# A change to a kernel

A Trainium2 kernel in raw Bass. Each change is traced through the code before it is run; then its result is given, and at the end why.

## The inputs

From the reference program:

~~~python
D_MODEL = 1024
BATCH = 1
SEQ = 256
DEPTH = 2
DEC_BATCH = 8
DEC_SEQ = 1
PAST_LEN = 1024
PAGE_SIZE = 128
HEAD_DIM = 64
MOBA_HEADS = 8
NSA_HEADS = 8
NSA_KV_HEADS = 2
NSA_GROUP = NSA_HEADS // NSA_KV_HEADS
ATTN_HEADS = MOBA_HEADS + NSA_HEADS
MOBA_BLOCK = 256
MOBA_TOPK = 3
CMP_BLOCK = 32
CMP_HIDDEN = 2 * HEAD_DIM
SEL_BLOCK = 64
SEL_TOPK = 16
WINDOW = 512
WIN_QBLOCK = 128
Q_CHUNK = 16
NUM_BUCKETS = 32
MAX_DISTANCE = 128
S5_GROUP_CH = 16
S5_GROUPS = D_MODEL // S5_GROUP_CH
S5_STATE = 64
DT_MIN = 0.001
DT_MAX = 0.1
D_FF = 4 * D_MODEL
N_ATTN_LAYERS = (DEPTH + 1) // 2
N_SSM_LAYERS = DEPTH // 2
MOBA_W = MOBA_HEADS * HEAD_DIM
NSA_Q_W = NSA_HEADS * HEAD_DIM
NSA_KV_W = NSA_KV_HEADS * HEAD_DIM
IN_COLS = 3 * MOBA_W + NSA_Q_W + 6 * NSA_KV_W + 3 * NSA_HEADS
SCALE = HEAD_DIM ** -0.5
EPS = 1e-6
kernel_name = "moba_nsa_s5_hybrid_step"
~~~

The reference program's inputs, by name, type and shape:

~~~text
x_prompt: float32 [1, 256, 1024]
x_sample: float32 [8, 1, 1024]
cache_moba_kv: float32 [1, 80, 128, 2, 8, 64]
cache_nsa_kv: float32 [1, 80, 128, 4, 2, 64]
state_nsa_win: float32 [1, 8, 512, 2, 2, 64]
state_s5: float32 [1, 8, 2, 64, 64]
page_table: int32 [8, 8]
c_prompt: float32 [1, 1024]
c_sample: float32 [8, 1024]
rel_bias: float32 [32, 16]
attn_norm_g: float32 [1, 1024]
attn_ada_w: float32 [1, 1024, 3072]
attn_ada_b: float32 [1, 3072]
attn_w_in: float32 [1, 1024, 2840]
attn_qk_g: float32 [1, 6, 64]
nsa_cmp_pos: float32 [1, 2, 32, 64]
nsa_cmp_w1: float32 [1, 2, 2048, 128]
nsa_cmp_w2: float32 [1, 2, 128, 64]
attn_w_out: float32 [1, 1024, 1024]
ssm_norm_g: float32 [1, 1024]
ssm_ada_w: float32 [1, 1024, 3072]
ssm_ada_b: float32 [1, 3072]
s5_a_re: float32 [1, 64, 64]
s5_a_im: float32 [1, 64, 64]
s5_log_dt: float32 [1, 64]
s5_b_re: float32 [1, 64, 64, 16]
s5_b_im: float32 [1, 64, 64, 16]
s5_c_re: float32 [1, 64, 16, 64]
s5_c_im: float32 [1, 64, 16, 64]
s5_d: float32 [1, 1024]
s5_w_glu: float32 [1, 1024, 2048]
mlp_norm_g: float32 [2, 1024]
mlp_ada_w: float32 [2, 1024, 3072]
mlp_ada_b: float32 [2, 3072]
mlp_w1: float32 [2, 1024, 4096]
mlp_w2: float32 [2, 4096, 1024]
~~~

## The kernel

This version passes the check below. Parts that the changes do not touch are left out, as marked.

~~~python
from contextlib import ExitStack
import concourse.bass as bass
from concourse import mybir
F32 = mybir.dt.float32
I32 = mybir.dt.int32
ALU = mybir.AluOpType
ACT = mybir.ActivationFunctionType
AX = mybir.AxisListType.X
DS = bass.DynSlice
P = 128
D = 1024
KC = D // P
TP, TS = 256, 8
T = TP + TS
PAST, PAGE = 1024, 128
PAGES = PAST // PAGE
POOL = 80
HD = 64
MOBA_H, NSA_H, KVH, GRP = 8, 8, 2, 4
IN_COLS = 2840
MQ, MK, MV, NQ, KCMP, VCMP, KSEL, VSEL, KWIN, VWIN, GATE = 0, 512, 1024, 1536, 2048, 2176, 2304, 2432, 2560, 2688, 2816
SCALE = HD ** -0.5
EPS = 1e-6
NEG = -1e30
CMP = 32
SEG = 128
NT = 32
LAG = 4
STEPS = TP // LAG
ARENA = 28672
EARLY = (0, 0, 0, 4, 8, 12, 16)
SMALL, S5_LOADS = 14, 12
OH_TZ, OH_PG, OH_CS, OH_OWN, OH_CP, OH_ALL = 0, 384, 1408, 1536, 1544, 3592
C_ID, C_MB, C_G, C_DM, C_AM, C_NI, C_MC, C_OM, C_GT, C_JM, C_SL, C_ALL = 0, 128, 130, 138, 146, 150, 154, 162, 226, 290, 294, 303
TWO_PI_A, TWO_PI_B, TWO_PI_C = 6.28125, 0.0019350051879882812, 3.019916050561733e-07
ROUND = 12582912.0
def at(ap, *dims):
    return bass.AP(tensor=ap.tensor, offset=ap.offset, ap=[list(ap.ap[0])] + [list(d) for d in dims])
SLOTS = 4
# ... lines 40 to 46 stand in the diff
    return 16 * (seq // SLOTS + 1)
def mlp_full(n):
    return sum(32 if PANEL["glu"] <= m < PANEL["w1_1"] else 16 for m in range(n % SLOTS, n + 1, SLOTS))
def mlp_done(n):
# ... lines 51 to 59 stand in the diff
    def __init__(self, sem):
        self.small_loaded = sem("small_loaded")
        self.x_loaded = sem("x_loaded")
        self.s5_rows_loaded = sem("s5_rows_loaded")
        self.s5_loaded = sem("s5_loaded")
        self.ones_made = sem("ones_made")
        self.tz_stored = sem("tz_stored")
        self.bias_back = sem("bias_back")
        self.mm_done = sem("mm_done")
        self.small_tr = sem("small_tr")
        self.small_ev = sem("small_ev")
        self.bias_mm = sem("bias_mm")
        self.bias_ev = sem("bias_ev")
        self.csil_ready = sem("csil_ready")
        self.c_tr = sem("c_tr")
        self.c_ev = sem("c_ev")
        self.x_tr = sem("x_tr")
        self.x_ev = sem("x_ev")
        self.sq_ready = sem("sq_ready")
        self.ssq_ready = sem("ssq_ready")
        self.rt_ready = sem("rt_ready")
        self.h_mul = sem("h_mul")
        self.h_ready = sem("h_ready")
        self.hs_ready = sem("hs_ready")
        self.mods_ready = sem("mods_ready")
        self.x_ready = sem("x_ready")
        self.z_ev = sem("z_ev")
        self.zs_normed = sem("zs_normed")
        self.z_normed = sem("z_normed")
        self.gates_ready = sem("gates_ready")
        self.z_stored = sem("z_stored")
        self.q_bc = sem("q_bc")
        self.q_bc_ev = sem("q_bc_ev")
        self.qk_tr = sem("qk_tr")
        self.qk_ev = sem("qk_ev")
        self.scored = sem("scored")
        self.moba_scored = sem("moba_scored")
        self.zdup_ready = sem("zdup_ready")
        self.cmp_tr = sem("cmp_tr")
        self.cmp_ev = sem("cmp_ev")
        self.cmp_odd = sem("cmp_odd")
        self.gelu_ev = sem("gelu_ev")
        self.pb_mm = sem("pb_mm")
        self.pb_ev = sem("pb_ev")
        self.cmp2_mm = sem("cmp2_mm")
        self.kc_ss = sem("kc_ss")
        self.kc_std = sem("kc_std")
        self.kdup_ready = sem("kdup_ready")
        self.kcp_tr = sem("kcp_tr")
        self.kcp_ev = sem("kcp_ev")
        self.gate_sum = sem("gate_sum")
        self.mx_in = sem("mx_in")
        self.mx_tr = sem("mx_tr")
        self.mx_diag = sem("mx_diag")
        self.mx_bc = sem("mx_bc")
        self.log_ready = sem("log_ready")
        self.p_exp = sem("p_exp")
        self.p_ready = sem("p_ready")
        self.l_done = sem("l_done")
        self.pv_done = sem("pv_done")
        self.osum_ready = sem("osum_ready")
        self.osum_mm = sem("osum_mm")
        self.oTs_ready = sem("oTs_ready")
        self.cp_mm = sem("cp_mm")
        self.cp_log = sem("cp_log")
        self.cp_exp = sem("cp_exp")
        self.cp_ready = sem("cp_ready")
        self.cp_tr = sem("cp_tr")
        self.cp_tev = sem("cp_tev")
        self.pr_s = sem("pr_s")
        self.pr_log = sem("pr_log")
        self.pr_exp = sem("pr_exp")
        self.pr_p = sem("pr_p")
        self.pr_tr = sem("pr_tr")
        self.pr_tev = sem("pr_tev")
        self.pr_pv = sem("pr_pv")
        self.pr_oev = sem("pr_oev")
# ... lines 137 to 173 left out
        self.c_loaded = sem("c_loaded")
# ... lines 175 to 188 left out
def program(nc, I, O):
    scratch = nc.dram_tensor("toeplitz_rows", [16, 384], F32).ap()
    with ExitStack() as ctx:
        def sb(name, shape, dt=F32):
            return ctx.enter_context(nc.sbuf_tensor("sb_" + name, shape, dt))
        def sem(name):
            return ctx.enter_context(nc.semaphore(name))
# ... lines 196 to 198 left out
        ring = sb("ring", [P, SLOTS, 4096])
# ... lines 200 to 206 left out
        pt = sb("pt", [1, 64], I32)
# ... lines 208 to 215 left out
        kv = take(KVS * 512).rearrange("p (s c) -> p s c", s=KVS)
# ... lines 217 to 222 left out
        spt = take(1536)
        biasP, biasC, biasO, biasCP = take(128), take(8), take(16, 8), take(128)
        s_win, own = take(256), take(192, 8)
        m1, mx, diag, lsum, lrec = take(64), take(1, 64), take(64, 64), take(64), take(3)
        gcol, gtmp, zero32 = take(3), take(24), take(32)
        ss, sss, gates, gates_s = take(56), take(28, 8), take(48), take(24, 8)
        posT, pbias, w2c = take(32), take(2), take(128)
        kvp, kpd, kcTp, s_cs, s_cp = take(256, 8), take(256, 8), take(16), take(64), take(128)
        nmin, lrow, wrow = take(8), take(8), take(8)
        ssc, cw, m16, l16, s4 = take(8), take(16), take(16), take(16), take(256, 8)
        pcT = take(512, 8)
        dm, gt, s32 = take(8), take(8), take(32)
        assert used[0] <= ARENA, used[0]
        onehot = arena[0:33, 0:OH_ALL]
        xrow = [qb[:, 0:2, :].rearrange("p b c -> p (b c)"), qb[:, 2:4, :].rearrange("p b c -> p (b c)"),
                qb[0:TS, 4:6, :].rearrange("p b c -> p (b c)")]
        rel = qb[0:33, 6, 0:16]
        crow, csil = pbuf[0:9, 0:1024], pbuf[0:9, 1024:2048]
        vecA, vecB = pbuf[0:120, 2048:2176], pbuf[0:16, 2176:2304]
        posrow, tz = qkT[0:32, 0:128], qkT[0:16, 128:512]
        pb_rows = qkT[:, 512:768]
        sqf = sq[:, :, :].rearrange("p k t -> p (k t)")
        cp_rows = spt[:, 1056:1312]
        late1 = qkT[:, 1024:2048].rearrange("p (i k c) -> p i k c", i=2, k=2)
        scr = qb.rearrange("p b c -> p (b c)")[0:TS, 1536:3072]
        prod, s_raw, s_log = sqf[:, 0:1024], sqf[:, 1024:1536], sqf[:, 1536:2048]
        hg = spt[:, 0:1056]
        keysT, qT = qb[:, 0:2, :], qb[:, 2, 0:64].rearrange("p (b h) -> p b h", b=8)
        zs_part = qkT[:, 0:1024].rearrange("p (i c) -> p i c", i=2)
        hs32 = pbuf[:, 2048:2304].rearrange("p (k b) -> p k b", k=KC)
        pairs = arena[:, 0:8192]
        p_pairs = kvc
        sp_, pT = spt[:, 0:768], spt[:, 768:1536]
        sps, pTs = (sp_, z[:, 0, 0:768]), (pT, z[:, 1, 0:768])
        otmp, oacc, obr = z[:, 1, 768:896], z[:, 0, MV:MV + 512], z[:, 1, MV:MV + 512]
        wbuf = sqf[:, 0:2048]
        omoba = z[:, 0, MV:MV + 512]
        zdup = spt[:, 0:1024].rearrange("p (t s h c) -> p t s h c", t=2, s=2, h=2)
        used[0] = 0
        actT = take(32 * T).rearrange("p (f t) -> p f t", f=32)
        BT = take(LAG * 2048).rearrange("p (e r k n) -> p e r k n", e=4, r=2, k=8)
        cosT = take(NT * STEPS).rearrange("p (e k t) -> p e k t", e=4, k=8)
        sinT = take(NT * STEPS).rearrange("p (e k t) -> p e k t", e=4, k=8)
        decT = take(NT * STEPS).rearrange("p (e k t) -> p e k t", e=4, k=8)
        h0 = take(512).rearrange("p (b r q) -> p b r q", b=8, r=2)
        xs5 = take(512).rearrange("p (b r q) -> p b r q", b=8, r=2)
        st = take(24 * 32).rearrange("p (i q) -> p i q", i=24)
        work = take(4096)
        assert used[0] <= ARENA, used[0]
        panels = ring.rearrange("p s c -> p (s c)")[:, 0:8192].rearrange("p (s c) -> p s c", s=SLOTS)
        upper = ring.rearrange("p s c -> p (s c)")[:, 8192:16384]
        CT = upper.rearrange("p (m r k c) -> p m r k c", m=LAG, r=2, k=8)
        craw = upper[:, 0:2048].rearrange("p (r k j n) -> p r k j n", r=2, k=8, j=2)
        s5row = upper[0:32, 2048:2432].rearrange("p (i c) -> p i c", i=3)
        hrow = upper[:, 2432:2944].rearrange("p (a c) -> p a c", a=4)
        s5dt = upper[0:32, 2944:2946]
        braw = upper[:, 4096:5120].rearrange("p (r q c) -> p r q c", r=2, q=NT)
        bbar = sqf[:, 0:1024].rearrange("p (r q c) -> p r q c", r=2, q=NT)
        tmps = sqf[:, 1024:2048]
        bdia = work.rearrange("p (s r q j c) -> p s r q j c", s=2, r=2, q=NT, j=2)
        K3 = work[:, 0:768].rearrange("p (k d c) -> p k d c", k=8, d=LAG - 1)
        us = work[:, 3072:3328].rearrange("p (k e b) -> p k e b", k=8, e=4)
        finrow = work[:, 3328:3968].rearrange("p (i c) -> p i c", i=5)
        xlast = work[:, 3968:4032]
        ss8 = cT[:, 0, 8:16]
        U = [sqf[:, c:c + 1024].rearrange("p (k e t) -> p k e t", k=4, e=4) for c in (1024, 0)]
        yT = sq
        X = arena[:, 0:NT * 2 * (STEPS + 1)].rearrange("p (q r t) -> p q r t", q=NT, r=2)
        zin = arena[:, 4160:6208].rearrange("p (e c) -> p e c", e=4)
        t12 = arena[:, 6208:8256].rearrange("p (i s c) -> p i s c", i=2, s=2)
        yrow = arena[:, 8448:8448 + 3072].rearrange("p (t c) -> p t c", t=3)
        sig = arena[:, 2112:2112 + 2 * T].rearrange("p (i t) -> p i t", i=2)
        glu = arena[:, 2640:2640 + 2 * T].rearrange("p (i t) -> p i t", i=2)
        psum = ctx.enter_context(nc.psum_tensor("psum", [P, 8, 512], F32))
        bank = [psum[:, i, :] for i in range(8)]
        N = Signals(sem)
        ring_full = [sem(f"ring_full{i}") for i in range(SLOTS)]
# ... lines 300 to 308 stand in the diff
        def _(sp):
            sp.dma_start(pt[:], I["page_table"].rearrange("b (o p) -> o (b p)", o=1)).then_inc(N.c_loaded, 16)
            sp.dma_start(crow[0:1, :], I["c_prompt"]).then_inc(N.c_loaded, 16)
            sp.dma_start(crow[1:9, :], I["c_sample"]).then_inc(N.c_loaded, 16)
            sp.dma_start(cst[:], I["c_cst"]).then_inc(N.c_loaded, 16)
            for t in range(2):
                sp.dma_start(xrow[t], I["x_prompt"][0, t * P:(t + 1) * P, :]).then_inc(N.x_loaded, 16)
            sp.dma_start(xrow[2], I["x_sample"].rearrange("b t d -> (b t) d")).then_inc(N.x_loaded, 16)
            small = [
                (onehot, I["c_onehot"]), (rel[0:32, :], I["rel_bias"]), (rel[32:33, :], I["c_one"]),
                (vecA[0:24, :], I["attn_ada_b"].rearrange("a (r c) -> (a r) c", c=P)),
                (vecA[24:48, :], I["mlp_ada_b"][0].rearrange("(r c) -> r c", c=P)),
                (vecA[48:72, :], I["ssm_ada_b"].rearrange("a (r c) -> (a r) c", c=P)),
                (vecA[72:96, :], I["mlp_ada_b"][1].rearrange("(r c) -> r c", c=P)),
                (vecA[96:104, :], I["attn_norm_g"].rearrange("a (r c) -> (a r) c", c=P)),
                (vecA[104:112, :], I["ssm_norm_g"].rearrange("a (r c) -> (a r) c", c=P)),
                (vecA[112:120, :], I["s5_d"].rearrange("a (r c) -> (a r) c", c=P)),
                (vecB, I["mlp_norm_g"].rearrange("a (r c) -> (a r) c", c=P)),
                (posrow, I["nsa_cmp_pos"][0].rearrange("a (i e) d -> (a i) (e d)", e=2)),
                (w2c.rearrange("p (a d) -> p a d", a=2), I["nsa_cmp_w2"][0].rearrange("a h d -> h a d")),
                (qkg, I["attn_qk_g"][0].partition_broadcast(P)),
            ]
            assert len(small) == SMALL
            for dst, src in small:
                sp.dma_start(dst, src).then_inc(N.small_loaded, 16)
            sp.wait_ge(N.c_loaded, 64)
            moba = I["cache_moba_kv"][0].rearrange("n p a h d -> n p (a h d)")
            nsa = I["cache_nsa_kv"][0].rearrange("n p a h d -> n p (a h d)")
            def moba_units(first, col, runs):
                with sp.Fori(0, TS) as r:
                    found = runs(r)
                    for j in range(KVS):
# ... lines 341 to 349 stand in the diff
                        for g in range(4):
                            sp.dma_start(kv[:, u, g * P:(g + 1) * P],
                                         nsa[found[4 * (u % 2) + g], :, col:col + P].rearrange("n p c -> (n p) c")
                                         ).then_inc(kv_full[u], 16)
            def window_units(first, which, order):
                for n, b in enumerate(order):
                    sp.wait_ge(kv_free[n], first // KVS + 1)
                    sp.dma_start(kv[:, n, :].rearrange("p (t c) -> p t c", t=4),
                                 I["state_nsa_win"][0, b, :, which].rearrange("(t p) k d -> p t (k d)", p=P)
                                 ).then_inc(kv_full[n], 16)
            def cmp_units(r):
                for u in range(KVS):
                    if u % 4 == 0:
                        found = pages_at(r * 16 + u * 2, 8)
                    sp.wait_ge(kv_free[u], r + 1)
                    for g in range(2):
                        sp.dma_start(kv[:, u, 256 * g:256 * g + 256], nsa[found[2 * (u % 4) + g], :, 0:256].rearrange("n p c -> (n p) c")
                                     ).then_inc(kv_full[u], 16)
            cmp_units(0)
            cmp_units(1)
            sp.wait_ge(N.bias_ev, 1)
            sp.dma_start(scratch, tz).then_inc(N.tz_stored, 16)
            sp.wait_ge(N.tz_stored, 16)
            sp.dma_start(bias, toeplitz[0]).then_inc(N.bias_back, 16)
            cmp_units(2)
            cmp_units(3)
            def in_turn(at_page):
                low, high = (pages_at(at_page + first, 4) for first in (0, 4 * PAGES))
# ... lines 378 to 384 stand in the diff
            sp.wait_ge(N.x_ready, 1)
            sp.wait_ge(N.z_stored, 16 * 6)
            loads = [
                (s5row[:, 0, :], I["s5_a_re"][0].rearrange("(q j) n -> q (j n)", j=2)),
                (s5row[:, 1, :], I["s5_a_im"][0].rearrange("(q j) n -> q (j n)", j=2)),
                (s5dt, I["s5_log_dt"][0].rearrange("(q j) -> q j", j=2)),
                (hrow, I["state_s5"][0].rearrange("(a b) r (q j) n -> (b r q) a (j n)", b=2, j=2)),
            ]
            for i, name in enumerate(("s5_b_re", "s5_b_im")):
                for j in range(2):
                    loads.append((braw[64 * j:64 * j + 64, i], I[name][0].rearrange("(q j) n c -> j n q c", j=2)[j]))
            for i, name in enumerate(("s5_c_re", "s5_c_im")):
                for j in range(2):
                    loads.append((craw[:, i, :, j], I[name][0].rearrange("(k g) c n -> (g c) k n", g=8)))
            assert len(loads) == S5_LOADS
            for n, (dst, src) in enumerate(loads):
                sp.dma_start(dst, src).then_inc(N.s5_rows_loaded if n < 4 else N.s5_loaded, 16)
            sp.dma_start(O["win_sample"][0, :, 0:511].rearrange("b t a k d -> b (t a k d)"),
                         I["state_nsa_win"][0, :, 1:512].rearrange("b t a k d -> b (t a k d)")).then_inc(N.y_stored, 16)
            sp.wait_ge(N.fin_ev, 2)
            sp.dma_start(O["s5_prompt"][0, 0].rearrange("r (q j) n -> (r q) (j n)", j=2), finrow[0:64, 0, :]).then_inc(N.y_stored, 16)
            sp.dma_start(O["s5_sample"][0].rearrange("(a b) r (q j) n -> (b r q) a (j n)", b=2, j=2), finrow[:, 1:5, :]).then_inc(N.y_stored, 16)
            for t in range(3):
                sp.wait_ge(N.y_out_ev, 2 * (t + 1))
                dst = O["y_prompt"][0, t * P:(t + 1) * P, :] if t < 2 else O["y_sample"].rearrange("b t d -> (b t) d")
                sp.dma_start(dst, yrow[0:P if t < 2 else TS, t, :]).then_inc(N.y_stored, 16)
            sp.wait_ge(N.y_stored, 16 * 6)
        @block.gpsimd
        def _(pool):
            nc.gpsimd.memset(ones[:], 1.0).then_inc(N.ones_made, 1)
            nc.gpsimd.memset(cT[:], 0.0).then_inc(N.ones_made, 1)
            def room(seq):
                if seq >= SLOTS:
                    pool.wait_ge(N.mm_done, 4 * (seq - SLOTS + 1))
            def load(seq, src, dst=None):
                room(seq)
                s = seq % SLOTS
                pool.dma_start(ring[:, s, :].rearrange("p (k c) -> p k c", k=KC) if dst is None else dst, src
                               ).then_inc(ring_full[s], 16)
            def by_rows(w):
                return w.rearrange("(k p) c -> p k c", p=P)
            def load_ada(seq, w, first=0, end=6):
                for i in range(first, end):
                    load(seq + i, by_rows(w)[:, :, 512 * i:512 * i + 512])
            def load_cmp(seq):
                for kind in range(2):
                    load(seq + kind, I["nsa_cmp_w1"][0, kind].rearrange("(i p) h -> p i h", p=P),
                         ring[:, (seq + kind) % SLOTS, 0:2048].rearrange("p (i h) -> p i h", i=CMP // 2))
            load_ada(SEQ["ada0"], I["attn_ada_w"][0])
            load_cmp(SEQ["cmp"])
            def load_in(i):
                w = min(512, IN_COLS - 512 * i)
                s = W_IN_SEQ[i] % SLOTS
                load(W_IN_SEQ[i], by_rows(I["attn_w_in"][0])[:, :, 512 * i:512 * i + w],
                     ring[:, s, 0:KC * w].rearrange("p (k c) -> p k c", k=KC))
            for i in range(6):
                load_in(i)
                if i:
                    load_ada(ADA1_SEQ[i - 1] - (i - 1), I["mlp_ada_w"][0], i - 1, i)
            load_ada(ADA1_SEQ[5] - 5, I["mlp_ada_w"][0], 5, 6)
# ... lines 445 to 452 stand in the diff
                base = PANEL["w1_%d" % layer]
                w1 = by_rows(I["mlp_w1"][layer])
                if layer == 0:
                    pool.wait_ge(N.mm_done, 4 * SEQ["w_out"])
                    for j in range(SLOTS):
                        pool.dma_start(panels[:, j, :].rearrange("p (k c) -> p k c", k=KC),
                                       w1[:, :, 256 * j:256 * j + 256]).then_inc(mlp_full_at[j], 16)
                with pool.Fori(1 - layer, 4) as it:
                    for j in range(SLOTS):
                        pool.wait_ge(N.mm_done, it * 8 + mlp_done(base + j - SLOTS + 1))
                        pool.dma_start(panels[:, j, :].rearrange("p (k c) -> p k c", k=KC),
                                       w1[:, :, DS(it * 1024 + j * 256, 256)]).then_inc(mlp_full_at[j], 16)
                base = PANEL["w2_%d" % layer]
                w2 = I["mlp_w2"][layer].rearrange("(f p) c -> p f c", p=P)
                with pool.Fori(0, 4) as it:
                    for j in range(SLOTS):
                        pool.wait_ge(N.mm_done, it * 8 + mlp_done(base + j - SLOTS + 1))
                        pool.dma_start(panels[:, j, :].rearrange("p (f c) -> p f c", f=8),
                                       w2[:, 8 * j:8 * j + 8, DS(it * 256, 256)]).then_inc(mlp_full_at[j], 16)
            load_mlp(0)
            for i in range(8):
                n = PANEL["glu"] + i
                pool.wait_ge(N.mm_done, mlp_done(n - SLOTS + 1))
                for half in range(2):
                    pool.dma_start(panels[:, n % SLOTS, :].rearrange("p (k z c) -> p k z c", k=KC, z=2)[:, :, half, :],
                                   by_rows(I["s5_w_glu"][0])[:, :, half * D + P * i:half * D + P * i + P]
                                   ).then_inc(mlp_full_at[n % SLOTS], 16)
            load_mlp(1)
        def pairs_of(n, e, h):
            return at(pairs[64 * e:64 * e + 64, 2048 * h + 8 * (n % (2 * KVS)):], (4096, 2), (P, 16), (1, 8))
        def turned_of(n, e, h):
            return at(bank[2 + n % 2][64 * h:64 * h + 64, e:], (256, 2), (2, 16), (32, 8))
        def max_of(br):
            return bank[4][:, 128:264] if br in (1, 2) else bank[2][:, 0:136]
        def spread_of(br):
            return bank[4][:, 320:384] if br in (1, 2) else bank[3][:, 0:64]
        def l_of(br):
            c = (400, 0, 0, 300)[br]
            return bank[2 if br == 3 else 4][:, c:c + 1]
        def ada_row(i):
            return hT[:, 4 + 2 * (i % 2):6 + 2 * (i % 2), 0:TP]
        def late_row(i):
            return late1[:, i % 2]
        GROUPS = ((0, 16, 0), (NQ, 8, 16), (KSEL, 2, 24), (KWIN, 2, 26))
        GROUPS_S = GROUPS[1:]
        GAINS = ((MQ, 8, 0), (MK, 8, 1), (NQ, 8, 2), (KSEL, 2, 4), (KWIN, 2, 5))
        ADA_SEQ = tuple(tuple(SEQ[name] + i for i in range(6)) if name in SEQ else ADA1_SEQ for name in ("ada0", "ada1", "ada2", "ada3"))
        GAIN_AT = (96, 120, 104, 128)
        @block.tensor
        def _(pe):
            mm = nc.tensor.matmul
            def tr(out, in_, rows=P):
                return nc.tensor.transpose(out, in_, ident[0:rows, 0:rows])
            pe.wait_ge(N.csil_ready, 1)
            for k in range(KC):
                last = tr(bank[0][:, 9 * k:9 * k + 9], csil[:, P * k:P * k + P], 9)
            last.then_inc(N.c_tr, 1)
            def x_turn():
                pe.wait_ge(N.x_loaded, 48)
                for k in range(KC):
                    if k >= 2:
                        pe.wait_ge(N.x_ev, k - 1)
                    for t in range(3):
                        rows = P if t < 2 else TS
                        last = tr(bank[2 + k % 2][:, P * t:P * t + rows], xrow[t][:, P * k:P * k + P], rows)
                    last.then_inc(N.x_tr, 1)
            def small_turn():
                pe.wait_ge(N.small_loaded, 16 * SMALL)
                tr(bank[6][:, 0:120], vecA, 120)
                tr(bank[6][:, 120:136], vecB, 16)
                tr(bank[6][:, 136:168], posrow, 32).then_inc(N.small_tr, 1)
                mm(bank[4][0:16, 0:384], rel, onehot[:, OH_TZ:OH_TZ + 384], start=True, stop=True)
                for pg in range(PAGES):
                    mm(bank[5][:, 16 * pg:16 * pg + 16], onehot[:, OH_PG + P * pg:OH_PG + P * pg + P], rel, start=True, stop=True)
                mm(bank[5][:, 128:136], onehot[:, OH_CS:OH_CS + P], rel[:, 8:16], start=True, stop=True)
                mm(bank[5][0:8, 136:152], onehot[:, OH_OWN:OH_OWN + 8], rel, start=True, stop=True)
# ... lines 529 to 573 left out
            def turn_unit(seq):
                pe.wait_ge(kv_full[seq % KVS], kv_full_value(seq))
# ... lines 576 to 578 left out
                for x in range(4):
                    last = tr(bank[2 + seq % 2][:, P * x:P * x + P],
                              kv[:, seq % KVS, 256 * (x % 2) + P * (x // 2):256 * (x % 2) + P * (x // 2) + P])
                    if x == 0 and seq % (2 * KVS):
                        last.then_inc(kv_free[(seq - 1) % KVS], 1)
# ... lines 584 to 604 left out
            for kind in range(2):
                seq = SEQ["cmp"] + kind
# ... lines 607 to 612 left out
            for half in range(2):
# ... lines 614 to 625 left out
                for kind in range(2):
                    for i in range(CMP // 2):
                        last = mm(bank[kind][:, 0:256], w1k[kind][:, i, :], at(pairs[:, 4096 * kind + P * i:], (2048, 2), (1, P)),
                                  start=(i == 0), stop=(i == CMP // 2 - 1))
                        if kind == 0 and i == 0:
                            last.then_inc(kv_free[KVS - 1], 1)
# ... lines 632 to 635 left out
            def spread_q(col, banks):
                for b in range(TS):
                    if b >= 2:
                        pe.wait_ge(N.q_bc_ev, b - 1)
                    mm(banks[b % 2][:, 0:512], ident[0:TS, b:b + 1].to_broadcast([TS, P]), zs[:, col:col + 512],
# ... lines 641 to 691 left out
            def chunks_of(col, pair):
                return [z[:, t, col + P * c:col + P * c + P] for c in (2 * pair, 2 * pair + 1) for t in range(2)]
            pe.wait_ge(N.cmp_ev, 4 * KVS + 1)
            for kind in range(2):
                seq = SEQ["cmp_p"] + kind
# ... lines 697 to 733 left out
            def moba_pv(r):
                for j in range(KVS):
                    seq, half, pg = KV_MV + KVS * r + j, j % 2, 4 * (r % 2) + j // 2
                    rows = slice(64 * half + 32 * (pg % 2), 64 * half + 32 * (pg % 2) + 32)
                    pe.wait_ge(kv_full[seq % KVS], kv_full_value(seq))
                    mm(bank[5][rows, 0:512], p_of(half, r // 2, pg), kv[:, seq % KVS, :],
                       start=(r == 0 and pg < 2), stop=(r == 7 and pg == 7)).then_inc(kv_free[seq % KVS], 1)
# ... lines 741 to 755 left out
                              w2c[:, 64 * kind:64 * kind + 64], start=True, stop=True)
            last.then_inc(N.cmp2_mm, 1)
            pe.wait_ge(N.z_normed, 1)
            pe.wait_ge(N.ada_row, 6 * 3)
            turn([chunks_of(MQ, 0), chunks_of(MQ, 1), chunks_of(MK, 0), chunks_of(MK, 1)], 0)
            def pair_scores(i):
                if i:
                    pe.wait_ge(N.pr_log, i)
                for pr in range(2):
                    if i < 4:
                        r = slice(64 * pr, 64 * pr + 64)
                        q = qkT[r, TP * i:TP * i + TP]
                        k = qkT[r, 1024 + TP * i:1024 + TP * i + TP]
                    else:
                        h = i - 4
                        r = slice(64 * (h % 2), 64 * (h % 2) + 64)
                        q = qkT[r, TP * (h // 2):TP * (h // 2) + TP]
                        k = qkT[r, 1024 + 512 * pr + TP * (h // 4):1024 + 512 * pr + TP * (h // 4) + TP]
                    mm(bank[pr][:, 0:P], q[:, 0:P], k[:, 0:P], start=True, stop=True)
                    last = mm(bank[pr][:, P:P + TP], q[:, P:TP], k, start=True, stop=True)
                last.then_inc(N.pr_s, 1)
            def pair_rest(i, between=lambda: None):
                pe.wait_ge(N.pr_p, i + 1)
                if i:
                    pe.wait_ge(N.pr_tev, i)
                for pr in range(2):
                    for j in range(3):
                        last = tr(bank[2 + pr][:, P * j:P * j + P], sps[i % 2][:, 384 * pr + P * j:384 * pr + P * j + P])
                last.then_inc(N.pr_tr, 1)
                chunk = i if i < 4 else 4 + (i - 4) // 2
                ob = bank[6 + chunk % 2]
                if chunk >= 2 and (i < 4 or i % 2 == 0):
                    pe.wait_ge(N.pr_oev, chunk - 1)
                h = i - 4
                if i >= 4:
                    if i > 4:
                        pe.wait_ge(N.cp_tev, h)
                    for t in range(2):
                        c = (((h % 2) * 2 + t) * 4 + h // 2) * 8
                        last = tr(bank[4][0:8, TP + P * t:TP + P * t + P], s_cp[:, c:c + 8])
                    last.then_inc(N.cp_tr, 1)
                between()
                if i >= 4:
                    rows = slice(64 * (h % 2), 64 * (h % 2) + 64)
                    pe.wait_ge(N.cp_tev, h + 1)
                    mm(ob[rows, 0:TP], kvp[:, P + 64 * (h // 4):P + 64 * (h // 4) + 64], pcT[:, TP * (h % 2):TP * (h % 2) + TP],
                       start=True, stop=False)
                pe.wait_ge(N.pr_tev, i + 1)
                for pr in range(2):
                    if i < 4:
                        rows, v = slice(64 * pr, 64 * pr + 64), MV + 64 * (2 * i + pr)
                        first, final = True, True
                    else:
                        v = (VSEL, VWIN)[pr] + 64 * (h // 4)
                        first, final = False, pr == 1
                    pTp = pTs[i % 2][:, 384 * pr:384 * pr + 384]
                    mm(ob[rows, 0:TP], z[:, 0, v:v + 64], pTp[:, 0:TP], start=first, stop=False)
                    last = mm(ob[rows, P:TP], z[:, 1, v:v + 64], pTp[:, TP:384], start=False, stop=final)
                last.then_inc(N.pr_pv, 1)
            def pair_step(i, first, end):
                if i < end:
                    pair_scores(i)
                if i > first:
                    pair_rest(i - 1)
            pe.wait_ge(N.qk_ev, 4)
            pe.wait_ge(N.kc_copied, 1)
            pe.wait_ge(N.mods_ready, 3)
            pe.wait_ge(N.bias_back, 16)
            for b in range(5):
                if b:
                    moba_pv(b + 2)
                pair_step(b, 0, 4)
            moba_pv(7)
            for half in range(2):
                last = mm(bank[5][64 * half:64 * half + 32, 0:512], own_m[:, 32 * half:32 * half + 32], zs[:, MV:MV + 512],
                          start=False, stop=True)
# ... lines 832 to 838 stand in the diff
                    last = tr(bank[2 + n % 2][:, P * x:P * x + P], kv[:, seq % KVS, P * x:P * x + P])
                    if x == 0 and n:
                        last.then_inc(kv_free[(seq - 1) % KVS], 1)
                last.then_inc(N.keys_tr, 1)
            def score_keys(n):
                pe.wait_ge(N.keys_ev, n + 1)
                for x in range(4):
                    i = 4 * n + x
                    b, out = (i // 8, bank[6][:, 8 * i:8 * i + 8]) if n < 16 else (n - 16, bank[1][:, 8 * i - 256:8 * i - 248])
                    for g in range(4):
                        rows = slice(32 * g, 32 * g + 32)
                        last = mm(out[rows, :], keysT[:, n % 2, P * x + 32 * g:P * x + 32 * g + 32], qT[:, b, :], start=True, stop=True)
                        if n == 23 and x == g == 0:
                            last.then_inc(kv_free[(KV_SK + n) % KVS], 1)
                last.then_inc(N.keys_mm, 1)
            pe.wait_ge(N.zs_normed, 1)
            for h in range(NSA_H):
                last = mm(bank[0][64 * (h // GRP):64 * (h // GRP) + 64, 8 * h:8 * h + 8], zs[:, NQ + HD * h:NQ + HD * h + HD],
                          ident[0:TS, 0:TS], start=True, stop=True)
            last.then_inc(N.q_bc, 1)
            pe.wait_ge(N.gates_ready, 1)
            for half in range(2):
                for par in range(2):
                    rows = slice(64 * half + 32 * par, 64 * half + 32 * par + 32)
                    last = mm(bank[1][rows, 0:24], cst[0:8, C_GT + 32 * half:C_GT + 32 * half + 32], gates_s, start=True, stop=True)
            last.then_inc(N.small_tr, 1)
            def beside_keys(n):
                if n == 1:
                    pe.wait_ge(N.q_bc_ev, 9)
                    pe.wait_ge(N.osum_ready, 1)
                    for c in range(4):
                        last = mm(bank[0][:, 8 * c:8 * c + 8], omoba[:, P * c:P * c + P], gt, start=True, stop=True)
                    last.then_inc(N.osum_mm, 1)
                elif n == 3:
                    pe.wait_ge(N.kdup_ready, 1)
                    for h in range(KVH):
                        last = tr(bank[4][:, 384 + 8 * h:392 + 8 * h], kpd[:, P * h:P * h + P], 8)
                    last.then_inc(N.kcp_tr, 1)
                elif n == 4:
                    pe.wait_ge(N.oTs_ready, 1)
                    pe.wait_ge(N.small_ev, 2)
                    for half in range(2):
                        mm(bank[half][:, 0:512], s4[:, P * half:P * half + P], zs[:, NQ:NQ + 512], start=True, stop=True
                           ).then_inc(N.q_bc, 1)
                elif n == 7:
                    pe.wait_ge(N.kcp_ev, 1)
                    sums_max(1, s_cs, None)
                elif n == 8:
                    sums_spread(1)
                elif n == 10:
                    sums(1, None)
                    for half in range(2):
                        for par in range(2):
                            rows = slice(64 * half + 32 * par, 64 * half + 32 * par + 32)
                            last = mm(bank[5][rows, 0:P], zero32 if par else s_cs[:, 32 * half:32 * half + 32],
                                      kvc[:, 256 + P * half:256 + P * half + P], start=True, stop=True)
                    last.then_inc(N.pv_done, 1)
                if n in ADA3_AT:
                    i = ADA3_AT.index(n)
                    ada(3, bank[0:1], bank[7], first=i, end=i + 1)
                if n == 19:
                    sums_max(2, m1, own_s)
                elif n == 20:
                    sums_spread(2)
            pe.wait_ge(N.pr_oev, 4)
            for n in range(25):
                beside_keys(n)
                if n < 24:
                    turn_keys(n)
                if n == 1:
                    pe.wait_ge(N.q_bc_ev, 9)
                if n:
                    score_keys(n - 1)
            pe.wait_ge(N.zdup_ready, 1)
            pe.wait_ge(N.z_normed, 2)
            turn([chunks_of(NQ, 0), chunks_of(NQ, 1)] +
# ... lines 915 to 939 left out
            def selected_pv(u):
                seq = KV_SV + u
                pe.wait_ge(kv_full[seq % KVS], kv_full_value(seq))
                for g in range(4):
                    b, pg = u // 4 + 4 * (g % 2), 2 * (u % 4) + g // 2
                    last = page_pv(pbuf, b, pg, kv[:, seq % KVS, P * g:P * g + P], 0, u == 0, u == 15 and pg % 2 == 1)
                last.then_inc(kv_free[seq % KVS], 1)
# ... lines 947 to 961 left out
            for u in range(0, 8, 2):
                for n in (u, u + 1):
                    pe.wait_ge(kv_full[(KV_WV + n) % KVS], kv_full_value(KV_WV + n))
                for t in range(4):
                    for n in (u, u + 1):
                        last = page_pv(wbuf, W_ORDER[n], t, kv[:, (KV_WV + n) % KVS, P * t:P * t + P], P, u == 0 and t < 2, u == 6 and t == 3)
# ... lines 968 to 975 left out
            for i in range(2):
                seq = SEQ["w_out"] + i
# ... lines 978 to 1180 left out
        def _(act):
# ... lines 1182 to 1187 left out
            act.wait_ge(N.c_loaded, 64)
# ... lines 1189 to 1240 left out
            for half in range(2):
# ... lines 1242 to 1244 left out
                if half:
                    act.wait_ge(N.mm_done, 4 * (SEQ["cmp"] + 2))
# ... lines 1247 to 1280 left out
            act.wait_ge(N.mm_done, 4 * (SEQ["cmp_p"] + 2))
# ... lines 1282 to 1306 left out
            def pair_exp(i):
                act.wait_ge(N.pr_log, i + 1)
# ... lines 1309 to 1350 left out
            act.wait_ge(N.pr_log, 4)
# ... lines 1352 to 1355 left out
            def evac_keys(first, end):
                for n in range(first, end):
# ... lines 1358 to 1361 left out
                    if n + 1 in ADA3_AT:
                        i = ADA3_AT.index(n + 1)
# ... lines 1364 to 1403 left out
            def relu_last():
                act.wait_ge(N.x_ready, 3)
                act.sem_inc(N.relu_ev, 4)
                with act.Fori(0, 2) as it:
                    for m in range(16):
                        act.wait_ge(N.mm_done, it * 16 + mlp_done(PANEL["w1_1"]) + m + 1)
                        f(actT[:, DS(it * 16 + m, 1), :], psum[:, m % 4:m % 4 + 1, 0:T], ACT.Relu).then_inc(N.relu_ev, 1)
# ... lines 1411 to 1471 left out
        def _(dve):
# ... lines 1473 to 1532 left out
            for u in range(KVS):
                dve.sem_inc(kv_free[u], 1)
# ... lines 1535 to 1575 left out
            def head_norms(zv, ssv, groups, room, tiles, n):
                first = groups[0][2]
                heads = sum(nh for _, nh, _ in groups)
                for t in range(tiles):
                    off = 0
                    for c0, nh, _ in groups:
# ... lines 1582 to 1603 left out
            def own_logits(br, col):
                last = tt(own[:, 64 * br:64 * br + 64].rearrange("p (b h) -> p b h", b=8), at(sss[:, col:], (0, 8), (1, 8)),
# ... lines 1606 to 1631 left out
            with dve.Fori(0, TS) as b:
                for pg in range(PAGES):
                    dve.wait_ge(kv_full[pg], b * 16 + kv_full_value(KV_MK + pg))
                    if pg % 2 == 0:
                        dve.wait_ge(N.scored, b * 4 + pg // 2 + 1)
                    tt(prod[:, 512 * (pg % 2):512 * (pg % 2) + 512], kv[:, pg, :], qb[:, DS(b, 1), :].rearrange("p b c -> p (b c)"),
                       ALU.mult).then_inc(kv_free[pg], 1)
                    if pg % 2:
                        dve.wait_ge(kv_free[pg], b + KV_MK // KVS + 2)
                        last = red(sraw_b[:, DS(b, 1), 8 * (pg - 1):8 * (pg + 1)].rearrange("p b c -> p (b c)"),
# ... lines 1642 to 1708 left out
            def pair_log(i):
# ... lines 1710 to 1719 left out
                red(at(nm[:, 1:], (2, 2)), buf[:, :, P:384], AX, ALU.min).then_inc(N.pr_log, 1)
# ... lines 1721 to 1844 left out
            for k in range(KC):
                static_out(0, k, 4 * SEQ["w_out"] + k + 1, bank[k % 4])
            add_samples(0, 8)
            norm(1)
            def squares(layer):
                with dve.Fori(0, 2) as it:
                    for j in range(4):
                        dve.wait_ge(N.relu_ev, it * 16 + 36 * layer + 4 * j + 8)
                        v = actT[:, DS(it * 16 + 4 * j, 4), :]
                        tt(v, v, v, ALU.mult).then_inc(N.act_ready, 1)
            def mlp_out(n, layer, it):
                for m in range(4):
                    dve.wait_ge(N.mm_done, it * 16 + mlp_done(PANEL["w2_%d" % layer]) + 8 * (m // 2) + 7 + m % 2)
                    src, k = psum[:, m, :], DS(it * 4 + m, 1)
                    stt(out=xT[:, k, 0:TP].rearrange("p k t -> p (k t)"), in0=src[:, 0:TP],
                        scalar=mods[:, n, DS(it * 4 + 16 + m, 1), 0:1].rearrange("p k t -> p (k t)"),
                        in1=xT[:, k, 0:TP].rearrange("p k t -> p (k t)"), op0=ALU.mult, op1=ALU.add)
                    tt(tmp8x[:, k, :].rearrange("p k t -> p (k t)"), src[:, TP:T],
                       mods[:, n, DS(it * 4 + 16 + m, 1), 1:9].rearrange("p k t -> p (k t)"), ALU.mult).then_inc(N.out_free, 1)
# ... lines 1864 to 2099 left out
_INS = ["x_prompt", "x_sample", "cache_moba_kv", "cache_nsa_kv", "state_nsa_win", "state_s5", "page_table",
# ... lines 2101 to 2103 left out
        "mlp_norm_g", "mlp_ada_w", "mlp_ada_b", "mlp_w1", "mlp_w2"]
# ... lines 2105 to 2143 left out
def kernel(**inputs):
# ... lines 2145 to 2154 left out
    return tuple(r["out_" + n].reshape(shape) for (n, _), shape in zip(_OUTS, _SHAPES))
~~~

## The check

Each version is built for the chip and then run in the instruction-level simulator with its race detector on. The run must end, and the outputs must be finite and agree with the reference within bounds. A version can fail by a data race, a semaphore race, a deadlock, NaN or inf, wrong values, a read of memory that it has not written, or a refusal by the build. The simulator fills memory that was never written with NaN and refuses most reads of bytes that still belong to an earlier tile.

## Change 1, to the kernel above

~~~diff
--- before.py
+++ after.py
@@ -40,7 +40,7 @@
 SEQ = dict(ada0=0, cmp=6, cmp_p=20, ada2=22, ada3=28, w_out=34)
 W_IN_SEQ, ADA1_SEQ = (8, 9, 11, 13, 15, 17), (10, 12, 14, 16, 18, 19)
 W_ORDER = (0, 4, 1, 5, 2, 6, 3, 7)
-ADA3_AT = (11, 13, 15, 17, 19, 21)
+ADA3_AT = (9, 11, 13, 15, 18, 21)
 MLP_START = 36
 PANEL = dict(w1_0=0, w2_0=16, glu=32, w1_1=40, w2_1=56)
 def panel_full(seq):
@@ -51,9 +51,12 @@
     return 4 * MLP_START + 2 * n
 KVS = 8
 KV_CMP, KV_MK, KV_MV, KV_SK, KV_WK, KV_SV, KV_WV, KV_END = 0, 32, 96, 160, 176, 184, 200, 208
+BY_POOL = tuple(KV_SK + u for u in range(16) if u % 4 > 1)
 def kv_full_value(seq):
     total = 0
     for n in range(seq % KVS, seq + 1, KVS):
+        if n in BY_POOL:
+            continue
         total += 32 if n < KV_MK else 64 if KV_SK <= n < KV_WK or KV_SV <= n < KV_WV else 16
     return total
 class Signals:
@@ -300,9 +303,10 @@
         mlp_full_at = [sem(f"mlp_full{i}") for i in range(SLOTS)]
         kv_full = [sem(f"kv_full{i}") for i in range(KVS)]
         kv_free = [sem(f"kv_free{i}") for i in range(KVS)]
+        selected_full = {i: sem(f"selected_full{i}") for i in range(KVS) if i % 4 > 1}
         block = ctx.enter_context(nc.Block())
-        def pages_at(first, n):
-            _, values = nc.values_load_multi_w_load_instructions(pt[0:1, DS(first, n)], [mybir.EngineType.SP], min_val=0, max_val=POOL - 1)
+        def pages_at(first, n, engine=mybir.EngineType.SP):
+            _, values = nc.values_load_multi_w_load_instructions(pt[0:1, DS(first, n)], [engine], min_val=0, max_val=POOL - 1)
             return [DS(v, 1) for v in values]
         toeplitz = [bass.AP(tensor=scratch.tensor, offset=h0_ * 384, ap=[[1, P], [384, 8], [1, 256]]) for h0_ in (0, 8)]
         @block.sync
@@ -341,9 +345,9 @@
                         sp.wait_ge(kv_free[j], r + first // KVS + 1)
                         sp.dma_start(kv[:, j, :], moba[found[j], :, col:col + 512].rearrange("n p c -> (n p) c")
                                      ).then_inc(kv_full[j], 16)
-            def nsa_units(first, col, runs):
+            def nsa_units(first, col, runs, units=range(KVS)):
                 with sp.Fori(0, 2) as r:
-                    for u in range(KVS):
+                    for u in units:
                         if u % 2 == 0:
                             found = runs(r, u)
                         sp.wait_ge(kv_free[u], r + first // KVS + 1)
@@ -378,7 +382,7 @@
                 return [p for pair in zip(low, high) for p in pair]
             moba_units(KV_MK, 0, lambda r: pages_at(r * 8, 8))
             moba_units(KV_MV, 512, lambda r: in_turn(r * 4))
-            nsa_units(KV_SK, 256, lambda r, u: pages_at(r * 32 + u * 4, 8))
+            nsa_units(KV_SK, 256, lambda r, u: pages_at(r * 32 + u * 4, 8), (0, 1, 4, 5))
             window_units(KV_WK, 0, range(TS))
             nsa_units(KV_SV, 384, lambda r, u: in_turn(r * 16 + 2 * u))
             window_units(KV_WV, 1, W_ORDER)
@@ -445,8 +449,18 @@
             load_cmp(SEQ["cmp_p"])
             pool.wait_ge(N.moba_scored, 1)
             load_ada(SEQ["ada2"], I["ssm_ada_w"][0])
-            pool.wait_ge(N.pr_log, 4)
-            load_ada(SEQ["ada3"], I["mlp_ada_w"][1])
+            load_ada(SEQ["ada3"], I["mlp_ada_w"][1], 0, 4)
+            selected = I["cache_nsa_kv"][0].rearrange("n p a h d -> n p (a h d)")
+            pool.wait_ge(N.c_loaded, 64)
+            for first in (2, 6, 10, 14):
+                found = pages_at(4 * first, 8, mybir.EngineType.Pool)
+                for u in (first, first + 1):
+                    pool.wait_ge(kv_free[u % KVS], (KV_SK + u) // KVS)
+                    for g in range(4):
+                        pool.dma_start(kv[:, u % KVS, g * P:(g + 1) * P],
+                                       selected[found[4 * (u % 2) + g], :, 256:256 + P].rearrange("n p c -> (n p) c")
+                                       ).then_inc(selected_full[u % KVS], 16)
+            load_ada(SEQ["ada3"], I["mlp_ada_w"][1], 4, 6)
             for i in range(2):
                 load(SEQ["w_out"] + i, by_rows(I["attn_w_out"][0])[:, :, 512 * i:512 * i + 512])
             def load_mlp(layer):
@@ -832,7 +846,10 @@
             last.then_inc(N.pv_done, 1)
             def turn_keys(n):
                 seq = KV_SK + n
-                pe.wait_ge(kv_full[seq % KVS], kv_full_value(seq))
+                if seq in BY_POOL:
+                    pe.wait_ge(selected_full[seq % KVS], 64 * (n // KVS + 1))
+                else:
+                    pe.wait_ge(kv_full[seq % KVS], kv_full_value(seq))
                 if n >= 2:
                     pe.wait_ge(N.keys_ev, n - 1)
                 for x in range(4):
~~~

### Trace

1. The hunks in order.
 - `ADA3_AT` goes from (11, 13, 15, 17, 19, 21) to (9, 11, 13, 15, 18, 21). It sets where the tensor queue runs `ada(3, bank[0:1], bank[7], ...)` in the key loop, and where the scalar queue evacuates it.
 - `BY_POOL` names KV_SK + u for u in 2, 3, 6, 7, 10, 11, 14, 15. `kv_full_value` skips them.
 - New semaphores `selected_full` for slots 2, 3, 6, 7; `pages_at` gains an engine.
 - `nsa_units` gains `units`; the KV_SK call uses (0, 1, 4, 5).
 - On the Pool queue the wait on `pr_log` goes, ada3 is split 4 + 2, and eight units are loaded into `kv` between the parts.
 - `turn_keys` waits on `selected_full` for those units.

2. `kv_full` counts. For slot 2, gens 0 to 3 give 32 each, 128; gens 4 to 19 give 16 each, 256; total 384. Gens 20 and 21 are skipped, so the KEY window unit at gen 22 (seq 178) expects 400. SP now issues nothing on `kv_full[2]` in gens 20 and 21, since `units` is (0, 1, 4, 5). Slot 0 keeps its 64 per gen. The counts agree.

3. `selected_full` counts. u = 2 posts four increments of 16, 64; u = 10 posts four more, 128. The reader waits `64 * (n // KVS + 1)`: n = 2 gives 64, n = 10 gives 128. Could the second unit's increments fill the first wait? Unit 10 waits `kv_free[2]` at 21, and the question of what 21 means belongs to step 6.

4. Page indices. SP used `pages_at(r * 32 + u * 4, 8)`: u = 2, r = 0 gives 8; Pool gives 4 * 2 = 8. For unit 10, SP gave 32 + 8 = 40 and Pool gives 40. `found[4 * (u % 2) + g]` is the same for both, and column 256 with width 128 matches. SP with units 0, 1, 4, 5 reloads `found` at 0 and 4, which are even. `pt` is written under `c_loaded`, and Pool waits for 64 on it. Addressing closes.

5. Is the Pool order free of a cycle? ada3 seq 31 needs `mm_done` at 4 * 28 = 112, which is seqs 0 to 27. Seqs 28 to 31 are consumed at n = 9, 11, 13, 15. Seq 32 needs seq 28 consumed, at n = 9, and is issued after unit 15, which needs slot 7's earlier release around n = 8. It is consumed at n = 18, and seq 33 at n = 21. No wait points backward. For the new spot n = 9, bank 0's q broadcast from n = 4 precedes `sums_max(1, s_cs, None)` at n = 7; the bodies of `ada` and `sums_max` are left out, so the bank handover rests on lines not printed. Dropping `pr_log` leaves the ring writes guarded by `room`, which waits on `mm_done`.

6. Now the slot release. What value of `kv_free` means that a slot is free for gen g? The vector queue starts each one with `dve.sem_inc(kv_free[u], 1)`. `cmp_units(r)` waits `r + 1`, so gen 0 waits 1. `moba_units` waits `r + first // KVS + 1`: KV_MK, r = 0 waits 5 for gen 4. The vector loop itself waits `b + KV_MK // KVS + 2` right after releasing gen b + 4, so 6 after gen 4. Hence kv_free = 1 + the number of released gens, and gen g needs g + 1.
 SP for KV_SK waits `r + first // KVS + 1` = 21 for gen 20. Pool waits `(KV_SK + u) // KVS`: u = 2 gives 162 // 8 = 20, u = 3 gives 20, u = 6 and 7 give 20, and u = 10, 11, 14, 15 give 21. Each is one less than the gen needs.

7. Which accesses are then open? Take slot 2, gen 19, seq 154: the last `moba_units(KV_MV, ...)` trip, r = 7. SP waits 7 + 12 + 1 = 20 and writes `kv[:, 2, :]`, all 512 columns. Value 20 is reached when `moba_pv(6)` releases gen 18. Pool's wait for u = 2 is also 20, and it writes `kv[:, 2, g * P:(g + 1) * P]` for g = 0 to 3, the same 512 columns. So the same increment lets both queues write the same bytes. The tensor queue's `moba_pv(7)` then reads that slot after `kv_full`, with nothing holding Pool back.

8. Could another wait on Pool put it after `moba_pv(7)`? Its earlier waits are `moba_scored`, `room` up to `mm_done` 112, and `c_loaded`. Seq 27 is the last ada2 panel. The tensor queue waits `N.ada_row` at 6 * 3 before the pair loop, which signals three ada sets done by then; `moba_pv(3)` to `(7)` come in and after that loop. So `mm_done` at 112 does not reach past `moba_pv(7)`. The removed `pr_log` wait at 4 would not have done so either, as `pair_log(3)` precedes `moba_pv(7)`. Nor do SP and Pool share an ordering: the Trainium skill's page on DMA says nothing orders DMAs across engines beyond the completion semaphore. The pair of writes is unordered.

9. The later units have the same form. Unit 10 waits 21 on slot 2, which is reached once gen 19 is released by `moba_pv(7)`, whereas gen 20 (unit 2) is to be released by `turn_keys(3)`. Unit 10 can thus overwrite unit 2's keys before they are transposed, and its increments could also help meet the first `selected_full` wait at 64. That second effect comes after the slot 2 overlap of step 7 in program order.

10. Weighing: the counts, page indices and ring order agree; the wait for a free slot is short by one gen. The first meeting is Pool's write of unit 2 against SP's write of gen 19 and the `moba_pv(7)` read, open on every schedule as nothing orders them. Wrong values and the mixed `selected_full` waits would follow. The forecast is a data race on `kv`.

Verdict before the run: it fails with a data race (chance of passing: 3 in 100).

### Result

The version failed with a data race.

~~~text
RaceCondition: Single-core race (core 0)
WRITE(sb_arena) without proper synchronization with prior op WRITE(sb_arena) that updates selected_full2 to 16, but this WRITE only waited on selected_full2 >= 0. Both are SDMA packets (numbered per (queue, engine) ring, over the whole run, in the order their producers registered them): prior is packets on SWDGE queue 0 (qPoolDynamic) engines 0,1,2,3,4,5,6,7,8,9,10,11,12,13,14,15 (#32 on engine 0); current is packets on HWDGE queue of SP (qSPDynamicHW) engines 0,1,2,3,4,5,6,7,8,9,10,11,12,13,14,15 (#209 on engine 0): different DMA queues, and nothing but a waited semaphore orders packets acros [cut]
Prior Instruction I-2380 :  PL DMACopy out=[dt.float32@sb_arena_set+9544:[[28672, 128], [1, 128]], R64[Pool_bcreg0_lo:Pool_bcreg0_hi]] in=[dt.float32@in_cache_nsa_kv_set:R[Pool_tmp_2378][[512, 128], [1, 128]], R64[Pool_bcreg0_lo:Pool_bcreg0_hi]] queue=qPoolDynamic mode=Copy oob_is_err=True cce_op=AluOpType.bypass single_packet=False ant_dge_precooked=False  update:S[selected_full2]+=16
Current Instruction I-1266 :  SP DMACopy out=[dt.float32@sb_arena_set+9544:[[28672, 128], [1, 512]], R64[SP_bcreg0_lo:SP_bcreg0_hi]] in=[dt.float32@in_cache_moba_kv_set:R[SP_tmp_1264][[1024, 128], [1, 512]], R64[SP_bcreg0_lo:SP_bcreg0_hi]] queue=qSPDynamicHW mode=Copy oob_is_err=True cce_op=AluOpType.bypass single_packet=False ant_dge_precooked=True  update:S[kv_full2]+=16
~~~

## Why change 1 failed

Another version passed the same check. Against the failing version:

~~~diff
--- before.py
+++ after.py
@@ -455,7 +455,7 @@
             for first in (2, 6, 10, 14):
                 found = pages_at(4 * first, 8, mybir.EngineType.Pool)
                 for u in (first, first + 1):
-                    pool.wait_ge(kv_free[u % KVS], (KV_SK + u) // KVS)
+                    pool.wait_ge(kv_free[u % KVS], (KV_SK + u) // KVS + 1)
                     for g in range(4):
                         pool.dma_start(kv[:, u % KVS, g * P:(g + 1) * P],
                                        selected[found[4 * (u % 2) + g], :, 256:256 + P].rearrange("n p c -> (n p) c")
~~~

The message pairs two writes of the same arena bytes, `sb_arena_set+9544`: Pool's I-2380, which updates `selected_full2`, and SP's I-1266, which updates `kv_full2` and reads `in_cache_moba_kv_set` 512 columns wide.

The rule comes from the code. The vector queue starts each slot with `dve.sem_inc(kv_free[u], 1)`, so `kv_free` is one plus the number of released generations, and generation g needs g + 1. SP follows this with `r + first // KVS + 1`. Pool waits `(KV_SK + u) // KVS`, which for u = 2 is 162 // 8 = 20, while generation 20 needs 21. SP's last `moba_units(KV_MV, ...)` trip waits 7 + 12 + 1 = 20 for the same slot. One release lets both queues write it. Which SP trip I-1266 was is not printed; the last is the likely one.

The repair adds `+ 1`, so Pool waits 21, which comes only after the tensor queue has released generation 19; that release follows its `kv_full` wait. This cures the fault.

A chip would be harmed too: the Trainium skill's DMA page says nothing orders DMAs across the 16 engines and that the completion semaphore is the ordering an author has. `moba_pv(7)` could then multiply selected keys as values (not run).

The trace in hindsight. The forecast was right. Step 6 decided it: 20 waited where 21 is needed; step 7 named the pair of writes.

Step 2 holds: `KV_WK` is 176, so sequence 178 is slot 2 of the key window at generation 22, and its 400 is 384 + 16. Generations 4 to 19 are sixteen terms of 16, 256, as the step says.

Step 8 rests partly on left-out lines about `ada_row`. Step 5 leaves the bodies of `ada` and `sums_max` open; the repaired version keeps the new `ADA3_AT` and passed, which settles that for the simulator. The release around n = 8 that step 5 names for unit 15 is the one it ought to await: the wait as printed, 175 // 8 = 21, is already met at `moba_pv(7)`, and only the repair's 22 waits for `turn_keys(8)`. Step 9's second overwrite goes with the same `+ 1`.

To carry over. When loads of a shared slot move to another queue, recompute the free-slot threshold from the semaphore's starting value and compare it with the formula the old queue used for the same generation.
